# A change to a kernel

A Trainium2 kernel in Tile. Each change is traced through the code before it is run; then its result is given, and at the end why.

## The inputs

From the reference program:

~~~python
D_MODEL = 1024
BATCH = 1
SEQ = 1024
DEPTH = 2
CHUNK = 64
PAST_CHUNKS = 8
BAND = (PAST_CHUNKS + 1) * CHUNK
PAD = PAST_CHUNKS * CHUNK
N_LAYERS_A = DEPTH // 2
N_LAYERS_B = DEPTH - N_LAYERS_A
HEAD_DIM = 64
A_HEADS = D_MODEL // HEAD_DIM
A_WIDTH = A_HEADS * HEAD_DIM
MAX_REL = 128
B_HEADS = D_MODEL // (2 * HEAD_DIM)
B_WIDTH = B_HEADS * 2 * HEAD_DIM
ROT_DIM = HEAD_DIM // 4
ROPE_THETA = 500000.0
Q_BLOCK = 128
RMS_EPS = 1e-6
NEG_INF = -1e30
kernel_name = "yoco_chunked_relpos_diff_attention_trunk"
_drawn_inputs = setup_inputs
def setup_inputs(seed: int = 0) -> dict:
    key = jax.random.key(seed)
    ks = jax.random.split(key, 20)
    f32 = jnp.float32
    nrm = lambda k, shp, s: jax.random.normal(k, shp, f32) * s
    x = jax.random.normal(ks[0], (BATCH, SEQ, D_MODEL), f32)
    offset = jax.random.randint(ks[1], (BATCH, 1), 0, 64, dtype=jnp.int32) * CHUNK
    positions = (offset + jnp.arange(SEQ, dtype=jnp.int32)[None, :]).astype(jnp.int32)
    return {
        "x": x,
        "positions": positions,
        "a_norm_pre": 1.0 + nrm(ks[2], (N_LAYERS_A, D_MODEL), 0.01),
        "a_w_in": nrm(ks[3], (N_LAYERS_A, D_MODEL, 4 * A_WIDTH), D_MODEL ** -0.5),
        "a_rel_bias": nrm(ks[4], (N_LAYERS_A, A_HEADS, 2 * MAX_REL + 1), 0.5),
        "a_w_out": nrm(ks[5], (N_LAYERS_A, A_WIDTH, D_MODEL), A_WIDTH ** -0.5),
        "a_norm_post": 1.0 + nrm(ks[6], (N_LAYERS_A, D_MODEL), 0.01),
        "kv_norm": 1.0 + nrm(ks[7], (D_MODEL,), 0.01),
        "kv_w": nrm(ks[8], (D_MODEL, 2 * B_WIDTH), D_MODEL ** -0.5),
        "b_norm_pre": 1.0 + nrm(ks[9], (N_LAYERS_B, D_MODEL), 0.01),
        "b_w_in": nrm(ks[10], (N_LAYERS_B, D_MODEL, 2 * B_WIDTH), D_MODEL ** -0.5),
        "b_lambda_q1": nrm(ks[11], (N_LAYERS_B, HEAD_DIM), 0.1),
        "b_lambda_k1": nrm(ks[12], (N_LAYERS_B, HEAD_DIM), 0.1),
        "b_lambda_q2": nrm(ks[13], (N_LAYERS_B, HEAD_DIM), 0.1),
        "b_lambda_k2": nrm(ks[14], (N_LAYERS_B, HEAD_DIM), 0.1),
        "b_subln": 1.0 + nrm(ks[15], (N_LAYERS_B, 2 * HEAD_DIM), 0.01),
        "b_w_out": nrm(ks[16], (N_LAYERS_B, B_WIDTH, D_MODEL), B_WIDTH ** -0.5),
        "b_norm_post": 1.0 + nrm(ks[17], (N_LAYERS_B, D_MODEL), 0.01),
    }
def setup_inputs(seed=0):
    import zlib
    import numpy as np
    out = dict(_drawn_inputs(seed))
    spreads = {}
    factors = {'a_norm_pre': 3.009,
     'a_norm_post': 5.557,
     'kv_norm': 7.52,
     'b_norm_pre': 7.511,
     'b_subln': 8.0,
     'b_norm_post': 8.0}
    for name, (base, spread) in spreads.items():
        noise = np.random.default_rng([zlib.crc32(name.encode()), seed]).standard_normal(out[name].shape)
        drawn = base * np.exp(spread * noise) if base else spread * noise
        out[name] = __import__('jax').numpy.asarray(drawn.astype(out[name].dtype))
    for name, factor in factors.items():
        out[name] = (out[name] * factor).astype(out[name].dtype)
    return out
~~~

## The kernel

This version passes the check below. Parts that the changes do not touch are left out, as marked.

~~~python
import heapq
import math
from collections import defaultdict
from contextlib import ExitStack
import concourse.bass as bass
import concourse.tile as tile
from concourse import mybir
from concourse.masks import make_identity
from concourse._compat import with_exitstack
F32 = mybir.dt.float32
F32R = mybir.dt.float32r
BF16 = mybir.dt.bfloat16
# ... lines 13 to 18 left out
S = 1024
D = 1024
P = 128
NT = S // P
NC = D // P
AH = 16
NREL = 257
EPS = 1e-6
NEG = -1.0e30
# ... lines 28 to 42 left out
def bcast_rows(ap, n):
    return ap.broadcast_to([P, n])
class Ticks:
    def __init__(self):
        self.pos = self.seq = 0
# ... lines 48 to 50 left out
    def at(self, t, fn):
        self.pre[max(t, self.pos)].append(fn)
    def after(self, t, fn, rank=1):
        self._put(max(t, self.pos), fn, rank)
    def later(self, k, fn, rank=1):
        self._put(self.pos + k, fn, rank)
# ... lines 57 to 59 left out
    def tick(self, n):
        todo = self.pre[self.pos]
# ... lines 62 to 64 left out
        if self.filler is not None:
            for _ in range(n):
                if next(self.filler, self) is self:
                    self.filler = None
                    break
            more = self.filler is not None
        todo = self.post[self.pos]
        while todo:
            heapq.heappop(todo)[2]()
        self.pos += 1
        return more
    def run(self, n, per):
        for _ in range(n):
            self.tick(per)
    def drain(self, per):
        while self.tick(per):
            pass
# ... lines 82 to 96 stand in the diff
    w_out_b = b_w_out[0].rearrange("(c p) n -> p c n", p=P)
    rel = a_rel_rev[0]
    cp = ctx.enter_context(tc.tile_pool(name="const", bufs=1))
    mp = ctx.enter_context(tc.tile_pool(name="main", bufs=2))
    dp = ctx.enter_context(tc.tile_pool(name="scratch", bufs=1, space=DRAM))
    psS = ctx.enter_context(tc.tile_pool(name="psS", bufs=1, space=PSUM))
    psP = ctx.enter_context(tc.tile_pool(name="psP", bufs=2, space=PSUM))
    psT = ctx.enter_context(tc.tile_pool(name="psT", bufs=3, space=PSUM))
    psV = ctx.enter_context(tc.tile_pool(name="psV", bufs=1, space=PSUM))
    bias_t = dp.tile([AH, NT + 1, P, 640], F32, name="bias_t")
    rev = dp.tile([AH, 383], F32, name="rev")
    skew = [dp.tile([P * 383], F32, name=f"skew{h}") for h in range(AH)]
    otA = [dp.tile([D, 256], F32, name=f"otA{p}") for p in range(4)]
    otB = [dp.tile([D, 256], F32, name=f"otB{p}") for p in range(4)]
# ... lines 111 to 116 stand in the diff
    halfpi = cp.tile([P, 1], F32, name="halfpi")
    def st():
        return mp.tile([P, 1], F32, tag="st", name="st", bufs=20)
    def acc_tile():
        return psP.tile([P, 512], F32, tag="pp", name="acc")
    def tp_tile():
        return psT.tile([P, 512], F32, tag="tp", name="tp")
    def av_tile():
        return psV.tile([P, 512], F32, tag="av", name="av")
    def transpose(dst, src):
        T.transpose(dst, src, ident)
# ... lines 128 to 131 left out
    def rstd_of(sums, n):
        r = st()
        if len(sums) == 2:
            G.tensor_scalar(out=r, in0=sums[0], scalar1=sums[1], scalar2=1.0 / n, op0=ALU.add, op1=ALU.mult)
            G.tensor_scalar(out=r, in0=r, scalar1=1.0, scalar2=EPS, op0=ALU.mult, op1=ALU.add)
        else:
            G.tensor_scalar(out=r, in0=sums[0], scalar1=1.0 / n, scalar2=EPS, op0=ALU.mult, op1=ALU.add)
        G.tensor_tensor(out=r, in0=r, in1=mhalf, op=ALU.pow)
        return r
    def sumsq(src, dump):
        ss = st()
        A.activation(dump, src, AF.Square, accum_out=ss)
        return ss
    def hi_of(src, hi):
        A.copy(out=hi, in_=src)
    def lo_of(src, hi, lo):
        V.tensor_tensor(out=lo, in0=src, in1=hi.bitcast(F32), op=ALU.subtract)
    def w_tile(name):
        return mp.tile([P, NC, P], F32R, tag="w", name=name, bufs=6)
    def w_split(w):
        hi, lo = w_tile("whi"), w_tile("wlo")
        for k in range(2):
            c = slice(k * 4, k * 4 + 4)
            K.later(k, lambda c=c: hi_of(w[:, c, :], hi[:, c, :]), 2)
            K.later(k + 1, lambda c=c: lo_of(w[:, c, :], hi[:, c, :], lo[:, c, :]), 2)
        return hi, lo
    class Weights:
        def __init__(self, specs):
            self.specs, self.raw, self.cut = specs, {}, {}
        def load(self, k, queue=adma):
            if k < len(self.specs) and k not in self.raw:
                view, n = self.specs[k]
                self.raw[k] = w_tile("wst").bitcast(F32)
                queue(out=self.raw[k], in_=view[n])
        def ready(self, k):
            return k in self.cut
        def split(self, k):
            self.load(k + 1)
            self.cut[k] = w_split(self.raw[k])
    class Prepared:
        def __init__(self, specs):
            self.specs, self.cut, self.begun = specs, {}, set()
        def prepare(self, k):
            view, n, gain = self.specs[k]
            w = mp.tile([P, D], F32, tag="h", name="w", bufs=4)
            w3 = w.rearrange("p (c n) -> p c n", n=P)
            adma(out=w3, in_=view[n])
            def cut():
                hi = mp.tile([P, D], F32, tag="h", name="wh", bufs=4)
                for j in range(2):
                    c = slice(j * 512, j * 512 + 512)
                    K.later(j, lambda c=c: hi_of(w[:, c], hi[:, c].bitcast(F32R)), 2)
                    K.later(j + 1, lambda c=c: lo_of(w[:, c], hi[:, c].bitcast(F32R), w[:, c].bitcast(F32R)), 2)
                K.later(4, lambda: [dma(out=wcut[k][:, 0, :], in_=hi), dma(out=wcut[k][:, 1, :], in_=w)])
            def scaled(half):
                c = slice(half * 4, half * 4 + 4)
                G.tensor_tensor(out=w3[:, c, :], in0=w3[:, c, :],
                                in1=gain[:, c].unsqueeze(2).broadcast_to([P, 4, P]), op=ALU.mult)
            for half in range(2):
                K.later(6 + half, lambda half=half: scaled(half), 2)
            K.later(8, cut)
        def load(self, k, queue=adma):
            if k < len(self.specs) and k not in self.cut:
                self.cut[k] = w_tile("whi"), w_tile("wlo")
                for l in range(2):
                    queue(out=self.cut[k][l].bitcast(F32), in_=wcut[k][:, l, :].rearrange("p (c n) -> p c n", n=P))
        def ready(self, k):
            return k in self.begun
        def split(self, k):
            self.begun.add(k)
            self.load(k + 1)
    def mm_group(w, xT):
        hi, lo = w
        acc = acc_tile()
        for c in range(NC):
            T.matmul(acc, lhsT=hi[:, c, :], rhs=xT(0, c), start=(c == 0), stop=False)
            yield acc
            T.matmul(acc, lhsT=hi[:, c, :], rhs=xT(1, c), start=False, stop=False)
            yield acc
# ... lines 211 to 222 stand in the diff
                m += 1
                if m == 2 and n + 1 < len(seq):
                    k = 4 * seq[n + 1][0] + seq[n + 1][1]
                    if not W.ready(k):
                        W.split(k)
                if m == 24:
                    done(u, kind, half, acc)
# ... lines 230 to 285 stand in the diff
    pl = cp.tile([P, 8], I32, name="pl")
    p0h = cp.tile([P, 2], I32, name="p0h")
    dh = cp.tile([P, 8], F32, name="dh")
    dl = cp.tile([P, 8], F32, name="dl")
    p0f = cp.tile([P, 2], F32, name="p0f")
    fr = cp.tile([P, 8], F32, name="fr")
    dev = cp.tile([P, 1], F32, name="dev")
    V.tensor_scalar(out=ph, in0=pcol, scalar1=16, scalar2=None, op0=ALU.arith_shift_right)
    V.tensor_scalar(out=pl, in0=pcol, scalar1=65535, scalar2=None, op0=ALU.bitwise_and)
    V.tensor_scalar(out=p0h[:, 0:1], in0=p0, scalar1=16, scalar2=None, op0=ALU.arith_shift_right)
    V.tensor_scalar(out=p0h[:, 1:2], in0=p0, scalar1=65535, scalar2=None, op0=ALU.bitwise_and)
    V.tensor_copy(out=p0f, in_=p0h)
    V.tensor_copy(out=fr, in_=frame)
    V.tensor_copy(out=dh, in_=ph)
    V.tensor_copy(out=dl, in_=pl)
    V.tensor_scalar(out=dh, in0=dh, scalar1=p0f[:, 0:1], scalar2=65536.0, op0=ALU.subtract, op1=ALU.mult)
    V.scalar_tensor_tensor(out=dl, in0=dl, scalar=p0f[:, 1:2], in1=fr, op0=ALU.subtract, op1=ALU.subtract)
    V.tensor_tensor(out=dl, in0=dl, in1=dh, op=ALU.add)
    V.tensor_tensor(out=dl, in0=dl, in1=dl, op=ALU.mult)
    V.tensor_reduce(out=dev, in_=dl, axis=AX.X, op=ALU.max)
    fps = tp_tile()
    transpose(fps[0:1, 0:P], dev)
    flf = cp.tile([1, 1], F32, name="flf")
    fli = cp.tile([1, 1], I32, name="fli")
    V.tensor_reduce(out=flf, in_=fps[0:1, 0:P], axis=AX.X, op=ALU.max)
    V.tensor_scalar(out=flf, in0=flf, scalar1=1.0, scalar2=None, op0=ALU.min)
    V.tensor_copy(out=fli, in_=flf)
# ... lines 313 to 328 stand in the diff
    sub = cp.tile([P, 1], F32, name="sub")
    kvg = cp.tile([P, NC], F32, name="kvg")
    bng = cp.tile([P, NC], F32, name="bng")
    fq = cp.tile([P, 1], F32, name="fq")
    cells = {}
    def small_loads():
        lt = lp.tile([P, 512], F32, tag="g", name="lt", bufs=2)
        cells["lv"] = lv = lt[:, 0:256].rearrange("p (k n) -> p k n", n=64)
        cells["lprod"] = lt[:, 256:384].rearrange("p (k n) -> p k n", n=64)
        for k, a in enumerate((lq1, lk1, lq2, lk2)):
            dma(out=lv[:, k, :], in_=a.broadcast_to([P, 64]))
        dma(out=sub, in_=b_subln.rearrange("o p -> p o"))
        dma(out=kvg, in_=kv_norm.rearrange("(c p) -> p c", p=P))
        dma(out=bng, in_=b_norm_pre[0].rearrange("(c p) -> p c", p=P))
        dma(out=fq, in_=rope_freq)
    def small_work():
        lv, lprod = cells["lv"], cells["lprod"]
        V.tensor_tensor(out=lprod, in0=lv[:, 0::2, :], in1=lv[:, 1::2, :], op=ALU.mult)
        V.tensor_reduce(out=lsum, in_=lprod, axis=AX.X, op=ALU.add)
        A.activation(lsum, lsum, AF.Exp)
        V.tensor_scalar(out=nlam, in0=lsum[:, 1:2], scalar1=lsum[:, 0:1], scalar2=-LAM_INIT,
                        op0=ALU.subtract, op1=ALU.add)
        V.tensor_scalar(out=sub, in0=sub, scalar1=0.5 * (1.0 - LAM_INIT), scalar2=None, op0=ALU.mult)
    def bias_skew(h):
        dma(out=skew[h].rearrange("(o p x) -> o p x", o=1, x=383),
            in_=rev[h:h + 1].unsqueeze(1).broadcast_to([1, P, 383]))
    def bias_build(h, k):
        def part1():
            b = mp.tile([P, D], F32, tag="h", name="b", bufs=4)
            dma(out=b[:, 384:640], in_=skew[h][127:127 + P * 382].rearrange("(p x) -> p x", x=382)[:, 0:256])
            K.later(4 if h < 2 else 7, lambda: part2(b))
        def part2(b):
            V.tensor_copy(out=b[:, 0:384], in_=b[:, 384:385].broadcast_to([P, 384]))
            V.memset(b[64:128, 0:64], NEG)
            V.memset(b[0:64, 576:640], NEG)
            dma(out=bias_t[h, NT], in_=b[:, 0:640])
        K.later(k, lambda: bias_skew(h))
        K.later(k + 4, part1)
    def uT_dst(R, t):
        half, k = t // 4, (t % 4) * P
        return lambda hl, cg: R[:, half * 8 + cg * 4:half * 8 + cg * 4 + 4, hl * 512 + k:hl * 512 + k + P]
    def uT(R):
        return lambda half: lambda hl, c: R[:, half * 8 + c, hl * 512:(hl + 1) * 512]
    def transposed(u, cg, dst, spare=False):
        pt = acc_tile() if spare else tp_tile()
        for k in range(4):
            c = cg * 4 + k
            transpose(pt[:, k * P:(k + 1) * P], u[:, c * P:(c + 1) * P])
# ... lines 377 to 391 stand in the diff
        def ks(par):
            return R[:, par * 8 + 2:par * 8 + 4, :]
        def vv(par, half):
            return R[:, par * 8 + 4 + half, :].rearrange("p (b n) -> p b n", b=4)
        def pt(ring):
            ptc[0] += 1
            return R[:, ring[ptc[0] % len(ring)], :].rearrange("p (l n) -> p l n", l=2)
        return qq, ks, vv, pt
    qqA, ksA, vvA, ptA = slots_of(R2)
    qqB, ksB, vvB, ptB = slots_of(R1)
    ptc = [0]
    def halves(m):
        return slice(64 * m, 64 * m + 64), slice(64 - 64 * m, 128 - 64 * m)
    def split_q(src, qq, half, k):
        def lo():
            for m in range(2):
                r, o = halves(m)
                q = qq(half, m)
                lo_of(src[r, :], q[r, 0, :], q[r, 1, :])
                dma(out=q[o].bitcast(F32), in_=q[r].bitcast(F32))
        def hi():
            for m in range(2):
                r, o = halves(m)
                hi_of(src[r, :], qq(half, m)[r, 0, :])
        K.later(k, hi)
        K.later(k + 1, lo)
    def split_k(src, kt, k):
        def hi():
            for m in range(2):
                r, o = halves(m)
                hi_of(src[r, :], kt[r, m, :])
        def lo():
            for m in range(2):
                r, o = halves(m)
# ... lines 426 to 434 stand in the diff
                transpose(pt[:, b * P:(b + 1) * P], vt[:, b * P:(b + 1) * P])
            pv = view(pt)
# ... lines 437 to 448 stand in the diff
    gA = defaultdict(list)
# ... lines 450 to 465 stand in the diff
        w = (i + 1 - j0) * P
        c0 = P if w == 5 * P else 0
        for a, b in ((c0, min(512, c0 + w)), (512, c0 + w)):
            for l in range(2):
                if a < b:
                    T.matmul(sp[:, a:b], lhsT=q[:, l, (i % 4) * P:(i % 4 + 1) * P],
# ... lines 472 to 474 left out
    def scores(sp, add, w):
        s = lp.tile([P, 1024], F32, tag="s", name="s", bufs=4)
        mx = st()
        V.tensor_tensor_reduce(out=s[:, 0:w], in0=sp, in1=add, op0=ALU.add,
                               op1=ALU.min, scale=-0.125, scalar=BIG, accum_out=mx)
        return s, mx
    def expo(s, mx, w):
        sums = st()
        A.activation(s[:, 0:w], s[:, 0:w], AF.Exp, bias=mx, scale=-1.0, accum_out=sums)
        return sums
    def attA(u, base):
        par = u % 2
        for sidx in range(8):
            pr, hh = sidx // 2, sidx % 2
            attA_pair(u, par, pr, hh, base + 6 * sidx)
    avs = {}
    def attA_pair(u, par, pr, hh, t0):
        i0, i1 = 2 * pr, 2 * pr + 1
        sm = {}
        def head(i, t):
# ... lines 495 to 497 left out
            def load():
                bt = lp.tile([P, 1024], F32, tag="bb", name="bt", bufs=3)
                dma(out=bt[:, 640 - w:640],
                    in_=bias_t[2 * u + hh, bass.ds(flag * (i - NT) + NT, 1)]
                    .rearrange("o p c -> (o p) c")[:, 640 - w:640])
                cell["b"] = bt
            def mm():
                cell["sp"] = qk(qqA, ksA(par), hh, i, j0)
# ... lines 506 to 532 left out
        def batch(b, grp, t):
            def tr():
                tp = tp_tile()
                col = 0
                for j, iis in grp:
                    for i in iis:
                        s, j0 = sm[i]
                        transpose(tp[:, col:col + P], s[:, (j - j0) * P:(j - j0 + 1) * P])
                        col += P
                pt = ptA((14, 15, 6, 7) if u < 7 else (15, 14))
                K.later(0, lambda: hi_of(tp[:, 0:col], pt[:, 0, 0:col]))
                K.later(1, lambda: lo_of(tp[:, 0:col], pt[:, 0, 0:col], pt[:, 1, 0:col]), 0)
                K.at(K.pos + (4 if u < 7 else 3), lambda: av(pt))
            def av(pt):
# ... lines 547 to 550 left out
                for n_, (j, iis) in enumerate(grp):
# ... lines 552 to 554 left out
                    last = b == len(groups) - 1 and n_ == len(grp) - 1
# ... lines 556 to 581 left out
    def wout(view, R, n, k):
        def chunks(c):
            cs = slice(n * 512, (n + 1) * 512)
            w = mp.tile([P, 2, 512], F32, tag="h", name="w", bufs=4)
            adma(out=w, in_=view[:, c:c + 2, cs])
            hi = R[:, n * 8 + c:n * 8 + c + 2, 0:512]
            lo = R[:, n * 8 + c:n * 8 + c + 2, 512:1024]
# ... lines 589 to 593 left out
    class OutTiles:
        def __init__(self, src):
            self.src, self.raw, self.cut = src, {}, {}
        def load(self, t):
            if t < NT:
                src = self.src[t // 2]
                assert stored[src.name] == 8
                o = w_tile("oT").bitcast(F32)
                dma(out=o, in_=src.rearrange("(c p) n -> p c n", p=P)[:, :, (t % 2) * P:(t % 2 + 1) * P])
                self.raw[t] = o
        def split(self, t):
            o = self.raw[t]
            hi, lo = w_tile("ohi"), w_tile("olo")
            G.tensor_scalar(out=hi, in0=o, scalar1=1.0, scalar2=1.0, op0=ALU.mult, op1=ALU.mult)
            K.later(1, lambda: lo_of(o, hi, lo), 2)
            self.cut[t] = (hi, lo)
    OUT = [(0, 0), (1, 0), (0, 1), (1, 1)] + [(t, n) for t in range(2, NT) for n in range(2)]
    def out_stream(O, R, gpost, res, dst, more):
        ys, fin = {}, {}
        for gi, (t, n) in enumerate(OUT):
            hi, lo = O.cut[t]
# ... lines 615 to 637 left out
        yg = lp.tile([P, 512], F32, tag="px", name="yg", bufs=3)
        dump = lp.tile([P, 512], F32, tag="px", name="dump", bufs=3)
        ss = sumsq(y, dump)
        V.tensor_tensor(out=yg, in0=y, in1=g, op=ALU.mult)
        return yg, ss
    def finish(t, first, second, h, dst, more):
        def a():
            r = rstd_of([first[1], second[1]], D)
            def b(n):
                cs = slice(n * 512, (n + 1) * 512)
                V.scalar_tensor_tensor(out=h[:, cs], in0=(first, second)[n][0], scalar=r, in1=h[:, cs],
                                       op0=ALU.mult, op1=ALU.add)
                dma(out=dst[:, cs], in_=h[:, cs])
# ... lines 651 to 654 left out
    def trig_tables(step):
# ... lines 656 to 679 left out
        todo.append(ts(n, ang, -1.0, None, ALU.mult))
        todo.append(lambda: V.tensor_tensor(out=n, in0=n, in1=ang, op=ALU.min))
        todo.append(lambda: A.activation(n, n, AF.Sin, bias=halfpi, scale=1.0))
        todo.append(lambda: A.activation(ang, ang, AF.Sin))
        todo.append(lambda: put(0, n))
        todo.append(lambda: put(1, ang))
        todo.append(ts(na, ang, -1.0, None, ALU.mult))
# ... lines 687 to 690 left out
    def layer_b_tiles():
        for k, nm in enumerate(("cos", "sin")):
            rot[nm] = lp.tile([P, S], F32, tag="bb", name=nm, bufs=3)
            G.memset(rot[nm], 1.0 - k)
            for m in (0, 8, 64, 72):
                dma(out=rot[nm][m:m + 8, :], in_=trig[0 if k == 0 else 1 + (m % 64 == 0)])
        rot["mask"] = mask = lp.tile([P, S], BF16, tag="mask", name="mask", bufs=1)
        G.memset(mask, 0.0)
        G.memset(mask[0:64, S - 64:S], NEG)
        for k in range(2):
            rot[k] = lp.tile([P, 512], F32, tag=f"sw{k}", name=f"sw{k}", bufs=1)
            G.memset(rot[k], 0.0)
    swc = [0]
    def rope(acc, half, then):
        cs = slice(half * 512, (half + 1) * 512)
        xs = lp.tile([P, 512], F32, tag="px", name="xs", bufs=3)
        w = rot[swc[0] % 2]
        swc[0] += 1
        def a():
            A.copy(out=xs, in_=acc)
            for m in (0, 64):
                dma(out=w[m:m + 8, :], in_=xs[m + 8:m + 16, :])
                dma(out=w[m + 8:m + 16, :], in_=xs[m:m + 8, :])
        K.later(0, a)
        K.later(2, lambda: G.tensor_tensor(out=xs, in0=xs, in1=rot["cos"][:, cs], op=ALU.mult))
        K.later(3, lambda: G.tensor_tensor(out=w, in0=w, in1=rot["sin"][:, cs], op=ALU.mult))
        K.later(6, lambda: V.tensor_tensor(out=xs, in0=xs, in1=w, op=ALU.add))
        then(xs, 6 + 1)
    def doneB(u, kind, half, acc):
        par = u % 2
        if kind == 0:
# ... lines 722 to 728 stand in the diff
            gate(acc, gB[u])
# ... lines 730 to 736 stand in the diff
        def part(m, t):
            def mm():
                cell["sp"] = qk(qqB, ksB(par), m, i, 0)
            def red():
                cell[m] = scores(cell["sp"], rot["mask"][:, S - w:S], w)
            def ex():
                cell[m, "sum"] = expo(*cell[m], w)
            K.at(t, mm)
            K.after(t, red, 0)
            K.after(t + 1, ex, 1)
        def norm():
            cell["r0"] = inverse(cell[0, "sum"])
        def mix():
# ... lines 750 to 753 left out
            V.tensor_scalar(out=cell["nc"], in0=cell[0, "sum"], scalar1=r1, scalar2=nlam,
                            op0=ALU.mult, op1=ALU.mult)
            V.scalar_tensor_tensor(out=s0[:, 0:w], in0=s1[:, 0:w], scalar=cell["nc"], in1=s0[:, 0:w],
                                   op0=ALU.mult, op1=ALU.add)
        part(0, t0)
        part(1, t0 + 3)
        K.after(t0 + 5, norm)
        K.after(t0 + 6, mix, 1)
        nbat = (i + 4) // 4
        def batch(b, t):
            j0 = 4 * b
            nb = min(4, i + 1 - j0)
            def tr():
                tp = tp_tile()
                s0 = cell[0][0]
                for k in range(nb):
                    transpose(tp[:, k * P:(k + 1) * P], s0[:, (j0 + k) * P:(j0 + k + 1) * P])
                pt = ptB((14, 15, 6, 7))
                K.later(0, lambda: hi_of(tp[:, 0:nb * P], pt[:, 0, 0:nb * P]))
                K.later(1, lambda: lo_of(tp[:, 0:nb * P], pt[:, 0, 0:nb * P], pt[:, 1, 0:nb * P]), 0)
                K.at(K.pos + 4, lambda: av(pt))
            def av(pt):
# ... lines 776 to 779 left out
                for k in range(nb):
                    for l in range(2):
                        n = 256 - l * P
                        T.matmul(acc[:, 0:n], lhsT=pt[:, l, k * P:(k + 1) * P], rhs=vvB(par, b)[:, k, 0:n],
# ... lines 784 to 787 left out
        def close(acc):
            tt = lp.tile([P, 256], F32, tag="o", name="tt", bufs=3)
            r0 = cell["r0"]
            def c2():
                V.scalar_tensor_tensor(out=tt[:, 0:P], in0=acc[:, 0:P], scalar=r0, in1=tt[:, 0:P],
                                       op0=ALU.mult, op1=ALU.add)
            def c3():
                cell["r"] = rstd_of([sumsq(tt[:, 0:P], tt[:, P:256])], P)
            def c4():
                V.tensor_scalar(out=tt[:, P:256], in0=tt[:, 0:P], scalar1=cell["r"], scalar2=None, op0=ALU.mult)
            def c5():
                if i % 2 == 0:
                    avs["o"] = tp_tile()
# ... lines 801 to 803 left out
            def c6():
                pr = i // 2
                ot = lp.tile([P, 256], F32, tag="o", name="ot", bufs=3)
                V.scalar_tensor_tensor(out=ot, in0=avs["o"][:, 0:256], scalar=sub,
                                       in1=gB[u][pr // 2][:, (pr % 2) * 256:(pr % 2 + 1) * 256],
                                       op0=ALU.mult, op1=ALU.mult)
                store(otB[pr], u, ot)
            K.later(0, lambda: A.activation(tt[:, 0:P], acc[:, P:256], AF.Copy, scale=r0), 0)
# ... lines 812 to 814 left out
            K.at(K.pos + 7, c5)
# ... lines 816 to 818 left out
    def load_gpost(src):
        g = mp.tile([P, D], F32, tag="gbc", name="gbc", bufs=1)
        dma(out=g, in_=src.broadcast_to([P, D]))
        gpost[0] = g
    def next_norm(t, h):
        z = mp.tile([P, D], F32, tag="h", name="z", bufs=4)
        r = rstd_of([sumsq(h, z)], D)
        K.later(1, lambda: A.activation(z, h, AF.Copy, scale=r))
        for cg in range(2):
            K.at(K.pos + (6 + cg if t == NT - 1 else 8 + 2 * cg), lambda cg=cg: transposed(z, cg, uT_dst(R2, t)))
    WB = Prepared([(w, off + u, gn) for u in range(8)
                   for w, off, gn in ((w_kv, 0, kvg), (w_in_b, 0, bng), (w_kv, NC, kvg), (w_in_b, NC, bng))])
    OA, OB = OutTiles(otA), OutTiles(otB)
    def tile_of(ap):
        return lambda t: ap[t * P:(t + 1) * P, :]
    FILL = 4
    out_a = START + 390
    start_b = out_a + 96
    out_b = start_b + 393
    def program():
        yield from proj_stream(WA, uT(R1), doneA, 3, True)
# ... lines 840 to 853 stand in the diff
        attA(u, START + 48 * u + 24)
        attB(u, start_b + 48 * u + 24)
    K.after(START + 14, small_loads)
    K.after(START + 28, small_work)
    K.after(START + 60, lambda: trig_tables(2))
    K.after(START + 40, lambda: load_gpost(a_norm_post))
    K.after(start_b + 40, lambda: load_gpost(b_norm_post))
    for k in range(32):
        K.after(START + 30 + 21 * k // 2, lambda k=k: WB.prepare(k))
    K.after(start_b - 14, lambda: WB.load(0))
    K.after(start_b - 40, layer_b_tiles)
    K.after(start_b - 11, lambda: WB.split(0))
    for O, w, R, t0, lead in ((OA, w_out_a, R1, out_a, 6), (OB, w_out_b, R2, out_b, 7)):
        wout(w, R, 0, t0 - 19)
        wout(w, R, 1, t0 - 2)
# ... lines 869 to 875 stand in the diff
def general_bias(nc, tc, gp, positions, rel, bias_t):
    V = nc.vector
    dma = nc.scalar.dma_start
    kk = gp.tile([P, S], I32, name="kk")
    k2 = gp.tile([P, S], I32, name="k2")
    kh = gp.tile([P, 512 + S], F32, name="kh")
    kl = gp.tile([P, 512 + S], F32, name="kl")
    qi = gp.tile([P, 24], I32, name="qi")
    ph = gp.tile([P, NT], F32, name="ph")
    pl = gp.tile([P, NT], F32, name="pl")
# ... lines 886 to 892 stand in the diff
    dma(out=qi[:, 0:8], in_=positions.rearrange("o (i p) -> p (o i)", p=P))
    for k in (kh, kl):
        V.memset(k[:, 0:512], 0.0)
    V.tensor_scalar(out=k2, in0=kk, scalar1=16, scalar2=None, op0=ALU.arith_shift_right)
    V.tensor_copy(out=kh[:, 512:512 + S], in_=k2)
    V.tensor_scalar(out=k2, in0=kk, scalar1=65535, scalar2=None, op0=ALU.bitwise_and)
    V.tensor_copy(out=kl[:, 512:512 + S], in_=k2)
    V.tensor_scalar(out=qi[:, 8:16], in0=qi[:, 0:8], scalar1=16, scalar2=None, op0=ALU.arith_shift_right)
    V.tensor_scalar(out=qi[:, 16:24], in0=qi[:, 0:8], scalar1=65535, scalar2=None, op0=ALU.bitwise_and)
    V.tensor_copy(out=ph, in_=qi[:, 8:16])
    V.tensor_copy(out=pl, in_=qi[:, 16:24])
    with tc.For_i(0, NT, 1) as i:
        V.tensor_scalar(out=idx, in0=kh[:, bass.ds(i * P, 640)], scalar1=ph[:, bass.ds(i, 1)], scalar2=65536.0,
                        op0=ALU.subtract, op1=ALU.mult)
        V.scalar_tensor_tensor(out=idx, in0=kl[:, bass.ds(i * P, 640)], scalar=pl[:, bass.ds(i, 1)], in1=idx,
# ... lines 908 to 924 stand in the diff
def _rope_constants():
    import numpy as np
    inv = np.power(np.float32(500000.0), -np.arange(8, dtype=np.float32) * np.float32(2.0) / np.float32(16)).astype(np.float32)
    return np.repeat(inv, 16).reshape(P, 1)
def kernel(**inputs):
    import numpy as np
    import concourse.bacc as bacc
    from concourse.bass_utils import run_bass_kernel_spmd
    nc = bacc.Bacc("TRN2", target_bir_lowering=False, num_devices=1, dynamic_dma_scratch_size=1024)
    arrays, args = {}, []
    def add(name, a):
        a = np.ascontiguousarray(a)
        arrays[f"in_{name}_dram"] = a
        args.append(nc.dram_tensor(f"in_{name}_dram", a.shape, mybir.dt.from_np(a.dtype), kind="ExternalInput").ap())
    for name in _INS:
# ... lines 940 to 949 stand in the diff
    r = run_bass_kernel_spmd(nc, [arrays], core_ids=[0])
    return r.results[0]["out_0_dram"]
~~~

## The check

Each version is built for the chip and then run in the instruction-level simulator with its race detector on. The run must end, and the outputs must be finite and agree with the reference within bounds. A version can fail by a data race, a semaphore race, a deadlock, NaN or inf, wrong values, a read of memory that it has not written, or a refusal by the build. The simulator fills memory that was never written with NaN and refuses most reads of bytes that still belong to an earlier tile. Tile gives a tile its slot at its first write; tiles of one tag take their slots in the order in which the code first writes them, while other ready work may be reordered; a deadlock over slots is found when the kernel is built.

## Change 1, to the kernel above

~~~diff
--- before.py
+++ after.py
@@ -82,15 +82,16 @@
 @with_exitstack
 def trunk(ctx, tc, x, positions, a_norm_pre, a_w_in, a_rel_rev, a_w_out, a_norm_post,
           kv_norm, kv_w, b_norm_pre, b_w_in, lq1, lk1, lq2, lk2, b_subln, b_w_out,
-          b_norm_post, rope_freq, out):
+          b_norm_post, rope_freq, x_t, out):
     nc = tc.nc
     V, A, G, T = nc.vector, nc.scalar, nc.gpsimd, nc.tensor
     dma = nc.sync.dma_start
     adma = nc.scalar.dma_start
     K = Ticks()
     START = 5
-    AV = 4
+    RS = (START + 12, START + 23)
     x2 = x[0]
+    xT = x_t.rearrange("(c p) n -> p c n", p=P)
     o2 = out[0]
     w_in_a, w_kv, w_in_b = a_w_in, kv_w, b_w_in
     w_out_a = a_w_out[0].rearrange("(c p) n -> p c n", p=P)
@@ -111,6 +112,7 @@
     hsc = [dp.tile([P, D], F32, name=f"hsc{t}") for t in range(NT)]
     trig = dp.tile([3, 8, S], F32, name="trig")
     wcut = [dp.tile([P, 2, D], F32, name=f"wcut{k}") for k in range(32)]
+    R1 = cp.tile([P, 16, 1024], F32R, name="R1")
     ident = cp.tile([P, P], F32, name="ident")
     mhalf = cp.tile([P, 1], F32, name="mhalf")
     mone = cp.tile([P, 1], F32, name="mone")
@@ -211,12 +213,12 @@
             T.matmul(acc, lhsT=lo[:, c, :], rhs=xT(0, c), start=False, stop=(c == NC - 1))
             yield acc
     ORDER = ((0, 0), (1, 0), (0, 1), (1, 1), (2, 0), (3, 0), (2, 1), (3, 1))
-    def proj_stream(W, xT, done, slow, quarters=False):
+    def proj_stream(W, xT, done, slow, pair=False):
         seq = [(u, kind, half) for u in range(8) for kind, half in ORDER]
-        if quarters:
-            yield from mm_quarters(W, xT(0), done)
+        if pair:
+            yield from mm_pair(W, xT(0), done)
         for n, (u, kind, half) in enumerate(seq):
-            if quarters and n < 2:
+            if pair and n < 2:
                 continue
             m = 0
             for acc in mm_group(W.cut[4 * u + kind], xT(half)):
@@ -230,56 +232,50 @@
                 yield
                 if n >= 61 and m % slow == 0:
                     yield
-    def mm_quarters(W, xT, done):
+    def mm_pair(W, xT, done):
         accs = [acc_tile(), acc_tile()]
-        for part in range(2):
-            cs = slice(part * 256, part * 256 + 256)
+        for c in range(NC):
             for kind in range(2):
                 hi, lo = W.cut[kind]
-                m = 0
-                for c in range(NC):
-                    for w, l in ((hi, 0), (hi, 1), (lo, 0)):
-                        T.matmul(accs[kind][:, cs], lhsT=w[:, c, :], rhs=xT(l, c)[:, cs],
-                                 start=(m == 0), stop=(m == 23))
-                        m += 1
-                        if m == 24 and part == 1:
-                            done(0, kind, 0, accs[kind])
-                        if m % 2 == 0:
-                            yield
+                for w, l in ((hi, 0), (hi, 1), (lo, 0)):
+                    last = c == NC - 1 and w is lo
+                    T.matmul(accs[kind], lhsT=w[:, c, :], rhs=xT(l, c), start=(c == 0 and w is hi and l == 0), stop=last)
+                    if last:
+                        done(0, kind, 0, accs[kind])
+                    yield
     pcol = cp.tile([P, 8], I32, name="pcol")
     p0 = cp.tile([P, 1], I32, name="p0")
     dma(out=pcol, in_=positions.rearrange("o (p j) -> p (o j)", j=8))
     adma(out=p0, in_=positions[:, 0:1].broadcast_to([P, 1]))
     rr = cp.tile([AH, 383], F32, name="rr")
     adma(out=rr[:, 127:383], in_=rel[:, 0:256])
+    gcol = cp.tile([P, NC], F32, name="gcol")
+    adma(out=gcol, in_=a_norm_pre)
     lp = ctx.enter_context(tc.tile_pool(name="late", bufs=2))
-    xts = {}
-    def x_load(t):
-        if t < 4:
-            xts[t] = mp.tile([P, D], F32, tag="h", name="xt", bufs=4)
-        elif t < 7:
-            xts[t] = lp.tile([P, D], F32, tag="s", name="xt", bufs=4)
+    raw, nat = {}, {}
+    def raw_load(k):
+        raw[k] = (mp if k < 4 else lp).tile([P, 2, 512], F32, tag="h" if k < 4 else "s", name="raw", bufs=4)
+        c = 2 * (k % 4)
+        dma(out=raw[k], in_=xT[:, c:c + 2, (k // 4) * 512:(k // 4 + 1) * 512])
+    def nat_load(t):
+        if t % 4 == 3:
+            nat[t] = mp.tile([P, D], F32, tag="gbc", name="nat", bufs=1)
         else:
-            xts[t] = lp.tile([P, D], F32, tag="bb", name="xt", bufs=3)
-        dma(out=xts[t], in_=x2[t * P:(t + 1) * P, :])
-    x_load(0)
-    gbc = mp.tile([P, D], F32, tag="gbc", name="gbc", bufs=1)
-    dma(out=gbc, in_=a_norm_pre.broadcast_to([P, D]))
-    x_load(1)
+            nat[t] = lp.tile([P, D], F32, tag="bb", name="nat", bufs=3)
+        dma(out=nat[t], in_=x2[t * P:(t + 1) * P, :])
     WA = Weights([(w_in_a, kc * NC + u) for u in range(8) for kc in (1, 0, 2, 3)])
     WA.load(0, dma)
-    x_load(2)
-    x_load(3)
+    raw_load(0)
     WA.load(1, dma)
+    for k in range(1, 4):
+        raw_load(k)
+    for t in range(4):
+        nat_load(t)
     make_identity(nc, ident)
     ctx.enter_context(tc.manual_schedule())
     G.memset(mhalf, -0.5)
     G.memset(mone, -1.0)
     G.memset(halfpi, 0.5 * math.pi)
-    xr = {}
-    squares = lp.tile([P, D], F32, tag="bb", name="squares", bufs=3)
-    def x_rstd(t):
-        return rstd_of([sumsq(xts[t], squares)], D)
     frame = cp.tile([P, 8], I32, name="frame")
     G.iota(frame, pattern=[[1, 8]], base=0, channel_multiplier=8)
     ph = cp.tile([P, 8], I32, name="ph")
@@ -313,16 +309,33 @@
     V.tensor_scalar(out=rr[:, 127:383], in0=rr[:, 127:383], scalar1=8.0, scalar2=None, op0=ALU.mult)
     V.tensor_copy(out=rr[:, 0:127], in_=rr[:, 127:128].broadcast_to([AH, 127]))
     dma(out=rev, in_=rr)
-    for t in range(2):
-        xr[t] = x_rstd(t)
+    def raw_hi(k):
+        for j in range(2):
+            c = 2 * (k % 4) + j
+            A.activation(R1[:, (k // 4) * 8 + c, 0:512], raw[k][:, j, :], AF.Copy, scale=gcol[:, c:c + 1])
+    def raw_lo(k):
+        for j in range(2):
+            c = 2 * (k % 4) + j
+            r = R1[:, (k // 4) * 8 + c, :]
+            V.scalar_tensor_tensor(out=r[:, 512:1024], in0=raw[k][:, j, :], scalar=gcol[:, c:c + 1],
+                                   in1=r[:, 0:512].bitcast(F32), op0=ALU.mult, op1=ALU.subtract)
+    def w_now(k):
+        hi, lo = w_tile("whi"), w_tile("wlo")
+        for j in range(2):
+            c = slice(j * 4, j * 4 + 4)
+            hi_of(WA.raw[k][:, c, :], hi[:, c, :])
+            lo_of(WA.raw[k][:, c, :], hi[:, c, :], lo[:, c, :])
+        WA.cut[k] = (hi, lo)
+    w_now(0)
+    raw_hi(0)
+    raw_lo(0)
     warm = tp_tile()
-    for k in range(22):
+    for k in range(12):
         transpose(warm[:, (k % 4) * P:(k % 4 + 1) * P], ident)
     flag = nc.values_load(fli[0:1, 0:1], min_val=0, max_val=1)
     with tc.tile_pool(name="general", bufs=1) as gp, tc.If(flag > 0, preferred_fallthrough_block=False):
         general_bias(nc, tc, gp, positions, rel, bias_t)
     rp = ctx.enter_context(tc.tile_pool(name="resident", bufs=1))
-    R1 = rp.tile([P, 16, 1024], F32R, name="R1")
     R2 = rp.tile([P, 16, 1024], F32R, name="R2")
     lsum = cp.tile([P, 2], F32, name="lsum")
     nlam = cp.tile([P, 1], F32, name="nlam")
@@ -377,15 +390,24 @@
         pv = pt.rearrange("p (c n) -> p c n", n=P)
         K.later(0, lambda: hi_of(pv, dst(0, cg)), 0)
         K.later(1, lambda: lo_of(pv, dst(0, cg), dst(1, cg)), 0)
-    def norm_in(t, k):
-        def b():
-            xt = xts[t]
-            r = x_rstd(t) if t not in xr else xr[t]
-            K.later(1, lambda: V.scalar_tensor_tensor(out=xt, in0=xt, scalar=r, in1=gbc,
-                                                      op0=ALU.mult, op1=ALU.mult), 0)
-            for cg in range(2):
-                K.at(K.pos + 2 + (t > 1) + cg, lambda cg=cg: transposed(xt, cg, uT_dst(R1, t)))
-        K.after(k, b)
+    rs, rcol = {}, {}
+    def stat(t):
+        rcol[t] = rstd_of([sumsq(nat[t], nat[t])], D)
+    def row_scale(half):
+        rb = lp.tile([P, 512], F32, tag="px", name="rb", bufs=3)
+        rs[half] = lp.tile([P, 512], F32, tag=f"sw{half}", name="rs", bufs=1)
+        for k in range(4):
+            V.tensor_copy(out=rb[:, k * P:(k + 1) * P], in_=rcol[4 * half + k].broadcast_to([P, P]))
+        def tr():
+            pt = tp_tile()
+            for k in range(4):
+                transpose(pt[:, k * P:(k + 1) * P], rb[:, k * P:(k + 1) * P])
+            K.later(0, lambda: A.copy(out=rs[half], in_=pt), 0)
+        K.at(K.pos + 1, tr)
+    def unscaled(acc, half, k):
+        t = lp.tile([P, 512], F32, tag="px", name="t", bufs=3)
+        K.later(k, lambda: V.tensor_tensor(out=t, in0=acc, in1=rs[half], op=ALU.mult), 0)
+        return t
     def slots_of(R):
         def qq(half, head):
             return R[:, half * 8 + head, :].rearrange("p (l n) -> p l n", l=2)
@@ -426,9 +448,11 @@
                 lo_of(src[r, :], kt[r, m, :], kt[o, m, :])
         K.later(k, hi)
         K.later(k + 1, lo)
-    def v_tokens(acc, view, hi, lo):
+    def v_copy(acc):
         vt = lp.tile([P, 512], F32, tag="px", name="vt", bufs=3)
         K.later(0, lambda: A.copy(out=vt, in_=acc))
+        return vt
+    def v_tokens(vt, view, hi, lo):
         def tr():
             pt = tp_tile()
             for b in range(4):
@@ -437,12 +461,16 @@
             K.later(0, lambda: hi_of(pv, hi))
             K.later(1, lambda: lo_of(pv, hi, lo))
         K.at(K.pos + 2, tr)
-    def gate(acc, gl):
+    def gate(acc, gl, half=None):
         th = lp.tile([P, 512], F32, tag="px", name="th", bufs=3)
         g = lp.tile([P, 512], F32, tag="g", name="g", bufs=2)
         gl.append(g)
-        K.later(0, lambda: A.activation(th, acc, AF.Tanh, scale=0.5))
-        K.later(1, lambda: V.scalar_tensor_tensor(out=g, in0=th, scalar=1.0, in1=acc, op0=ALU.add, op1=ALU.mult))
+        k = 0
+        if half is not None:
+            K.later(0, lambda: V.tensor_tensor(out=g, in0=acc, in1=rs[half], op=ALU.mult), 0)
+            acc, k = g, 1
+        K.later(k, lambda: A.activation(th, acc, AF.Tanh, scale=0.5))
+        K.later(k + 1, lambda: V.scalar_tensor_tensor(out=g, in0=th, scalar=1.0, in1=acc, op0=ALU.add, op1=ALU.mult))
     def store(dst, u, ot):
         dma(out=dst[u * P:(u + 1) * P, :], in_=ot)
         stored[dst.name] += 1
@@ -450,16 +478,17 @@
     gB = defaultdict(list)
     def doneA(u, kind, half, acc):
         par = u % 2
+        k = max(0, RS[half] + kind - K.pos) if u == 0 and kind < 2 else 0
         if kind == 0:
-            split_k(acc, ksA(par)[:, :, half * 512:half * 512 + 512], 0)
+            split_k(unscaled(acc, half, k), ksA(par)[:, :, half * 512:half * 512 + 512], k + 1)
         elif kind == 2:
             v = vvA(par, half).rearrange("p b (h l n) -> p b h l n", h=2, l=2)
-            v_tokens(acc, lambda pt: pt.rearrange("p (b h n) -> p b h n", b=4, h=2),
+            v_tokens(unscaled(acc, half, 0), lambda pt: pt.rearrange("p (b h n) -> p b h n", b=4, h=2),
                      v[:, :, :, 0, :], v[:, :, :, 1, :])
         elif kind == 1:
-            split_q(acc, qqA, half, 0)
+            split_q(unscaled(acc, half, k), qqA, half, k + 1)
         else:
-            gate(acc, gA[u])
+            gate(acc, gA[u], half)
     def qk(qq, ks, head, i, j0):
         sp = psS.tile([P, 1024], F32, tag="sp", name="sp")
         q = qq(i // 4, head)
@@ -722,7 +751,7 @@
             rope(acc, half, lambda xs, k: split_k(xs, ksB(par)[:, :, half * 512:half * 512 + 512], k))
         elif kind == 2:
             v = vvB(par, half).rearrange("p b (l n) -> p b l n", l=2)
-            v_tokens(acc, lambda pt: pt.rearrange("p (b n) -> p b n", b=4), v[:, :, 0, :], v[:, :, 1, :])
+            v_tokens(v_copy(acc), lambda pt: pt.rearrange("p (b n) -> p b n", b=4), v[:, :, 0, :], v[:, :, 1, :])
         elif kind == 1:
             rope(acc, half, lambda xs, k: split_q(xs, qqB, half, k))
         else:
@@ -730,7 +759,7 @@
     def attB(u, base):
         par = u % 2
         for i in range(NT):
-            attB_block(u, par, i, base + 6 * i + (max(0, 2 - i) if u == 0 else 0))
+            attB_block(u, par, i, base + 6 * i + (max(0, 4 - i) if u == 0 else 0))
     def attB_block(u, par, i, t0):
         w = (i + 1) * P
         cell = {}
@@ -840,14 +869,23 @@
         yield from out_stream(OA, R1, gpost, tile_of(x2), lambda t: hsc[t], next_norm)
         yield from proj_stream(WB, uT(R2), doneB, 2)
         yield from out_stream(OB, R2, gpost, lambda t: hsc[t], tile_of(o2), None)
-    for t in range(4, NT):
-        x_load(t)
-    for t in range(4):
-        norm_in(t, (0, 1, 2, 4)[t])
-    K.after(1, lambda: WA.split(0))
-    K.after(4, lambda: [WA.load(2, dma), WA.split(1)])
+    w_now(1)
+    for k in range(4, 8):
+        raw_load(k)
+    WA.load(2, dma)
     for t in range(4, 8):
-        norm_in(t, START + (1, 3, 5, 7)[t - 4])
+        nat_load(t)
+    for k in range(1, 4):
+        raw_hi(k)
+        raw_lo(k)
+    for t in range(8):
+        K.after((START + 1, START + 2, START + 3, START + 4, START + 13, START + 15, START + 17, START + 18)[t],
+                lambda t=t: stat(t))
+    for k in range(4, 8):
+        K.after(START + k + 3, lambda k=k: raw_hi(k))
+        K.after(START + k + 3, lambda k=k: raw_lo(k))
+    for half in range(2):
+        K.after(RS[half] - 3, lambda half=half: row_scale(half), 0)
     for h in range(AH):
         K.after(START + (1 if h < 2 else 48 * (h // 2) + 8 * (h % 2) - 12), lambda h=h: bias_build(h, 0))
     for u in range(8):
@@ -869,7 +907,7 @@
         K.after(t0 - lead, lambda O=O: O.load(0))
         K.after(t0 - lead + 1, lambda O=O: O.load(1))
         K.after(t0 - 3, lambda O=O: O.split(0))
-    K.run(START, 0)
+    K.pos = START
     K.filler = program()
     K.drain(FILL)
     K.run(20, 0)
@@ -886,7 +924,7 @@
     idx = gp.tile([P, 640], F32, name="idx")
     msk = gp.tile([P, 640], F32, name="msk")
     cnt = gp.tile([P, 1], F32, name="cnt")
-    acc = gp.tile([P, AH, 640], F32, name="acc")
+    acc = gp.tile([P, 8, 640], F32, name="acc")
     tab = gp.tile([P, AH, NREL], F32, name="tab")
     dma(out=kk, in_=positions.broadcast_to([P, S]))
     dma(out=tab, in_=rel.unsqueeze(0).broadcast_to([P, AH, NREL]))
@@ -908,17 +946,18 @@
                                op0=ALU.subtract, op1=ALU.add)
         V.tensor_scalar(out=idx, in0=idx, scalar1=128.0, scalar2=-128.0, op0=ALU.min, op1=ALU.max)
         V.tensor_scalar(out=idx, in0=idx, scalar1=128.0, scalar2=None, op0=ALU.add)
-        V.memset(acc, 0.0)
-        V.memset(cnt, 0.0)
-        with tc.For_i(0, NREL, 1) as t:
-            V.tensor_scalar(out=msk, in0=idx, scalar1=cnt, scalar2=8.0, op0=ALU.is_equal, op1=ALU.mult)
-            V.tensor_scalar(out=cnt, in0=cnt, scalar1=1.0, scalar2=None, op0=ALU.add)
-            for h in range(AH):
-                V.scalar_tensor_tensor(out=acc[:, h, :], in0=msk, scalar=tab[:, h, bass.ds(t, 1)],
-                                       in1=acc[:, h, :], op0=ALU.mult, op1=ALU.add)
-        V.memset(acc[64:128, :, 0:64], NEG)
-        V.memset(acc[0:64, :, 576:640], NEG)
-        dma(out=bias_t[:, bass.ds(i, 1)].rearrange("h o p c -> (o p) h c"), in_=acc)
+        for h0 in (0, 8):
+            V.memset(acc, 0.0)
+            V.memset(cnt, 0.0)
+            with tc.For_i(0, NREL, 1) as t:
+                V.tensor_scalar(out=msk, in0=idx, scalar1=cnt, scalar2=8.0, op0=ALU.is_equal, op1=ALU.mult)
+                V.tensor_scalar(out=cnt, in0=cnt, scalar1=1.0, scalar2=None, op0=ALU.add)
+                for h in range(8):
+                    V.scalar_tensor_tensor(out=acc[:, h, :], in0=msk, scalar=tab[:, h0 + h, bass.ds(t, 1)],
+                                           in1=acc[:, h, :], op0=ALU.mult, op1=ALU.add)
+            V.memset(acc[64:128, :, 0:64], NEG)
+            V.memset(acc[0:64, :, 576:640], NEG)
+            dma(out=bias_t[h0:h0 + 8, bass.ds(i, 1)].rearrange("h o p c -> (o p) h c"), in_=acc)
 _INS = ["x", "positions", "a_norm_pre", "a_w_in", "a_rel_bias", "a_w_out", "a_norm_post",
         "kv_norm", "kv_w", "b_norm_pre", "b_w_in", "b_lambda_q1", "b_lambda_k1",
         "b_lambda_q2", "b_lambda_k2", "b_subln", "b_w_out", "b_norm_post"]
@@ -940,10 +979,13 @@
         a = np.asarray(inputs[name])
         if name == "a_rel_bias":
             a = a[:, :, ::-1]
+        if name == "a_norm_pre":
+            a = a.reshape(NC, P).T
         if name in ("a_w_in", "kv_w", "b_w_in"):
             a = a.reshape(NC, P, -1, P).transpose(2, 1, 0, 3)
         add(name, a)
     add("rope_freq", _rope_constants())
+    add("x_t", np.asarray(inputs["x"])[0].T)
     args.append(nc.dram_tensor("out_0_dram", (1, S, D), F32, kind="ExternalOutput").ap())
     with tile.TileContext(nc) as tc:
         trunk(tc, *args)
~~~

### Trace

1. The hunks in order.
 - Signature: adds `x_t`, drops `AV`, adds `RS = (17, 28)` and the DRAM view `xT`.
 - `R1` moves from `rp` to `cp`, ahead of the conditional block.
 - `mm_quarters` becomes `mm_pair`: two full-bank accumulators (tag `pp`).
 - Input loads become `raw` (tags `h`, `s`) and `nat` (tags `bb`, `gbc`), plus `gcol`.
 - `raw_hi`, `raw_lo` and `w_now` come in; warm transposes fall from 22 to 12.
 - `norm_in` becomes `stat`, `row_scale` and `unscaled` (tags `st`, `px`, `sw0/1`, `tp`).
 - `v_tokens`, `gate` and `doneA` scale by `rs[half]`.
 - `attB` shifts the first blocks of u=0. The start-up schedule is rewritten, and `K.pos = START` replaces five empty ticks.
 - `general_bias` makes two passes of 8 heads. The host transposes `a_norm_pre` and adds `x_t`.

2. Are the new arguments bound rightly? `add("x_t", ...)` follows `rope_freq` and precedes the output, which is the signature's order. `x_t` is [D, S], so `xT` is [128, 8, 1024]. `a.reshape(NC, P).T` gives [128, 8] with entry [p, c] = g[128c+p], matching `gcol[:, c:c + 1]`. The parameter `xT` inside `mm_pair` shadows the view only there; `raw_load` sees the DRAM view.

3. SBUF, in bytes per partition. `lp`: g 4096, s 16384, bb 12288, px 6144, o 3072, mask 2048, sw 4096 = 48128. `mp`: w 24576, h 16384, gbc 4096, st 640 = 45696. R1 and R2: 131072. Printed `cp` tiles besides R1: ident 512, rr 1536, and 23 small ones at 32 = 2784. The sum is 227680. With a 1024-byte scratch, about 228,200 of the 229376 remains, a margin of about 500; growth is one 32-byte `gcol`.
 The general pool no longer has R1's room: kk, k2 8192; kh, kl 12288; idx, msk 5120; acc 20480; tab 16448; small about 192. That is 62720, below R2's 65536, so the halved `acc` makes it fit.

4. Does R1 hold what the projection reads? Chunk k=0 writes `R1[:, 0..1, 0:512]`, then `512:1024`. k=5 writes rows 8+2 and 8+3; k=7 writes 14 and 15. `uT(R1)` reads `half * 8 + c` with `hl * 512`. Half 0 (k=0..3) is issued before the drain; half 1 at ticks START+7 to +10, and its first reader is n=2 at START+12. Low part = x·g − hi, with `bitcast(F32)` on the read. All bytes are written first.

5. `mm_pair` by hand. c=0, kind 0: hi with l=0 carries `start`, then (hi,1), then (lo,0) without it. c=7 with `lo` carries `stop`. Each acc is its own bank, so one bit-clearing start per bank suffices, consistent with the Trainium skill's PSUM page. Forty-eight yields at four per tick fill START to START+11. Both `done` calls fall in START+11, giving k=1 and k=2, so the reads are at START+12 and START+13.

6. Slot question: n=2's acc needs a bank, yet its first matmul is emitted in the filler of START+12 and `unscaled` of acc0 in the post list of that tick. Is there a cycle? The V multiply needs acc0, finished, and `rs[0]`. The latter comes from transposes at START+10, earlier on PE, and an ACT copy. No earlier V or ACT work needs n=2. PE merely waits while V, a separate queue, frees the slot. Later: n=2 read at START+23, n=4 starts at +24; n=3 read at +24, n=5 starts at +30; acc1 read at +13, n=3 starts at +18. No cycle.

7. The same shape occurs with `nat_load(4)` on the sync queue. `bb` has three slots, held by nat 0, 1, 2, so nat 4 waits for `stat(0)`, emitted at START+1; nat 7 waits on `gbc` for `stat(3)` at START+4. Does any ACT, GpSimd or V instruction before those stats need a sync DMA behind them? ACT has `w_now(1)` and `raw_hi(1..3)`, whose loads were queued earlier. `raw_load(4..7)` and `WA.load(2)` precede the nat loads. Bias skew DMAs come behind, but their V reader, part2, is emitted at START+9 and no stat 0..3 waits on it. The chain drains.

8. Tag `w`, six slots: wst0, wst1, whi0, wlo0, whi1, wlo1, then wst2 takes wst0's, freed by `lo_of` in `w_now(0)`. At n=3, `split(2)` loads wst3 into wst1's slot, and whi2/wlo2 follow whi0/wlo0, last used at n=2. `ready(0)` and `ready(1)` are true because `w_now` fills `cut`. Nothing is split twice.

9. Row scale values. `rcol[t]` is per token; `rb` repeats it across 128 columns; the transpose yields pt[any row, token] = rstd. Acc is [feature, token], so multiplying by `rs[half]` equals normalising first. `rs[1]` is created at START+20, after stats at +13, +15, +17, +18, copied at +21 and first read at +23. Half 0: stats by +4, copied at +10, read at +12. The lambda looks `rs[half]` up late. `sumsq(nat[t], nat[t])` is an elementwise overwrite with no later reader.

10. Operand legality. `unscaled` has one PSUM and one SBUF input, within the PSUM page's limit of one PSUM tensor input. Split inputs are now both SBUF, `src[r]` and `kt[r]` at the same start partition, so no differing quadrants. GpSimd sees only SBUF tiles.

11. Tags `st`, `px`, `g`, `sw`. Sixteen `st` tiles precede START+24, below 20. `px`: rb at +9 freed at +10; t at +12, +13 freed by +14, +15; rb1 at +20 freed at +21; t at +23, +24. A gate's `g` is written at +35, after `lt` was last used at +28. `g` is then both input and output in place. `rot[k]` reuses `sw` at start_b−40 = START+446, while the last gate ends near START+391.

12. K and Q land one tick later. For u, Q half 1 high goes from +23 to +24; its reader in `attA(u)` is at 48u+48, so order holds. `attB` u=0 now offsets 4, 9, 14, 19, 24, 30: five-tick spacing, sp at t0 and t0+3 with each reduction in the same tick, so the single sp tile is free by t0+5. The batch offsets are left out; nothing printed breaks there. Bias-table load ticks are also left out; any wait there is for stats 4 to 6, which need nothing behind those loads.

13. `K.pos = START`: every printed schedule entry lies at START or later, so none is skipped. `general_bias` stores `bias_t[h0:h0 + 8]` from `acc[:, h]` with `tab[:, h0 + h]`; indices agree.

14. Weighing: no certain fault appears. The riskiest new accesses are the slots awaited before their last reader is emitted (steps 6 and 7); `K.at(K.pos + 1, tr)` and `stat` at START+1 to +4 close them, since neither depends on the waiting queue's later work. The remaining risk is a slot deadlock at build. The forecast is a pass.

Verdict before the run: it passes the check (chance of passing: 75 in 100).

### Result

The version read memory that it had not written, or went out of bounds.

~~~text
RuntimeError: Attempt to read data for sbuf tensor g_779 (id: 126) accessed memory that's uninitialized
~~~

## Trying a fix

The message says that sbuf tensor `g_779` (id 126) was read uninitialized. The scaled path of `gate`, reached from `doneA` by `gate(acc, gA[u], half)`, brings this about. Its multiply, `lambda: V.tensor_tensor(out=g, in0=acc, in1=rs[half], op=ALU.mult)`, is only queued by `K.later(0, ...)`. The next line, `acc, k = g, 1`, rebinds `acc` before the queue runs the lambda, and a Python closure looks the name up when it runs. The multiply therefore reads `g`, which it should write first, and never the PSUM accumulator. That rebinding line set the fault off. A repair can fix the multiply's input at queueing time while the tanh and final product still read `g`. A default argument does this in one line. `unscaled`, `row_scale` and `v_copy` rebind no captured name, so they need no change.

~~~diff
--- before.py
+++ after.py
@@ -468,5 +468,5 @@
         k = 0
         if half is not None:
-            K.later(0, lambda: V.tensor_tensor(out=g, in0=acc, in1=rs[half], op=ALU.mult), 0)
+            K.later(0, lambda acc=acc: V.tensor_tensor(out=g, in0=acc, in1=rs[half], op=ALU.mult), 0)
             acc, k = g, 1
         K.later(k, lambda: A.activation(th, acc, AF.Tanh, scale=0.5))
~~~

The default holds the accumulator, so the multiply fills `g` from PSUM and `rs[half]`. One tick later `th` reads `g`, and the last instruction forms (th + 1) times `g` in place. No tile, byte or tick is added, and both calls from the tick queue pass no argument. The multiply still takes one PSUM input. A later fault in the left-out attention lines or a value error could have been hidden, but the printed order supports a pass. Chance of passing: 88 in 100.

The patched version passed the check.

The run confirms that binding `acc` when the lambda is queued removes the fault; the patched version was not run on a chip. The patch cures it, adds no ordering and gives up nothing of the change. Keeping `acc` and naming the scaled tile apart in the later lambdas would do too. The forecast's "both calls from the tick queue" is loose: `heapq.heappop(todo)[2]()` is the one call printed, so the other is a guess at left-out lines.

## Why change 1 failed

The deciding rule comes from Python as the code uses it: a closure holds the variable, not its value at definition. In the kernel before the change `gate` never rebound `acc`, and that protected its late lookups.

A chip would be harmed too (not run): the emitted instruction multiplies leftover bytes, and the gate projection is never read.

The trace in hindsight. No step read `gate` as Python. Step 11 came nearest, with "`g` is then both input and output in place". That describes the final `scalar_tensor_tensor`; the multiply was assumed to take its input from PSUM. Step 4's "All bytes are written first" covered only R1, and no step asked who first writes `g`.

Step 9 even said "The lambda looks `rs[half]` up late" without applying the same rule to `acc`. The printed hunk was enough to find the fault.

Step 10's "one PSUM and one SBUF input" holds for `unscaled`; it does not hold for the gate's multiply as emitted, whose two inputs are both SBUF tiles. In the patched version it holds for both. Step 14 ranked slot waits as the main risk and found no certain fault, though one stood in every layer-A gate.

Three smaller slips did not bear on the fault. Step 1's "five empty ticks" were not empty: `norm_in` and `WA.split` were scheduled in them, and only the filler was absent. Step 1 also lists `v_tokens` among the parts that scale by `rs[half]`, but in layer A it only receives a tile that `unscaled` has already scaled. Step 12's "K and Q land one tick later" holds for u of 1 and up; for u=0 the `k` of `doneA` delays them further, and the high part of Q half 1 falls at START+25, still before its reader at START+48.

To carry over. Where a change rebinds a local after queueing a lambda that names it, evaluate the lambda with the value held when it runs, then check that the operand it then reads is the intended one and has an earlier writer.
